# A change to a kernel

A Trainium2 kernel in raw Bass. Each change is traced through the code before it is run; then its result is given, and at the end why.

## The inputs

From the reference program:

~~~python
D_MODEL = 1024
BATCH = 1
SEQ = 1024
DEPTH = 1
GRID_W = 64
CTX_LEN = 256
HEAD_DIM = 64
ATTN_WIDTH = D_MODEL // 2
N_Q_HEADS = ATTN_WIDTH // HEAD_DIM
N_KV_HEADS = N_Q_HEADS // 4
Q_PER_KV = N_Q_HEADS // N_KV_HEADS
KV_WIDTH = N_KV_HEADS * HEAD_DIM
WINDOW = 128
BLOCK = 128
ROPE_BASE = 10000.0
RWKV_WIDTH = D_MODEL // 2
RWKV_HEAD_DIM = 64
RWKV_HEADS = RWKV_WIDTH // RWKV_HEAD_DIM
DECAY_LORA = 32
ICLR_LORA = 32
GATE_LORA = 96
RWKV_IN_WIDTH = 3 * RWKV_WIDTH + DECAY_LORA + ICLR_LORA + GATE_LORA
SHORT_CONV = 3
N_BRANCHES = 2
IN_WIDTH = ATTN_WIDTH + 2 * KV_WIDTH + RWKV_IN_WIDTH + N_BRANCHES * D_MODEL
D_FF = 4 * D_MODEL
N_MOD = 6
NORM_EPS = 1e-6
LNX_EPS = 1e-5 * RWKV_HEAD_DIM
IN_SPLITS = [ATTN_WIDTH, ATTN_WIDTH + KV_WIDTH, ATTN_WIDTH + 2 * KV_WIDTH,
             ATTN_WIDTH + 2 * KV_WIDTH + RWKV_IN_WIDTH]
DEPTH_2 = 2
SGU_HEADS = 4
SGU_HEAD_DIM = 64
SGU_W = SGU_HEADS * SGU_HEAD_DIM
CHUNK = 128
FNET_GROUPS = 4
FNET_GROUP_DIM = 64
V_DIM = 128
def setup_inputs(seed=0):
    out = dict(first_inputs(seed))
    for name, value in second_inputs(seed + 1).items():
        if name != "x":
            out[name + "_2"] = value
    return out
def setup_inputs(seed=0):
    import zlib
    import numpy as np
    out = dict(_drawn_inputs(seed))
    spreads = {}
    factors = {'ctx': 4.329,
     'norm1_g': 3.337,
     'sink': 64.0,
     'decay_w0': 3.139,
     'decay_w2': 3.361,
     'k_k': 8.0,
     'k_a': 2.74,
     'lnx_w': 8.0,
     'lnx_b': 8.0,
     'ctx_2': 7.539,
     'c_ctx_2': 3.0,
     'b_ada_2': 4.355,
     'sgu_norm_2': 8.0,
     'b_sgu_2': 8.0,
     'q_lora_norm_2': 8.0,
     'kv_lora_norm_2': 8.0,
     'q_norm_2': 8.0,
     'k_norm_2': 8.0}
    for name, (base, spread) in spreads.items():
        noise = np.random.default_rng([zlib.crc32(name.encode()), seed]).standard_normal(out[name].shape)
        drawn = base * np.exp(spread * noise) if base else spread * noise
        out[name] = jnp.asarray(drawn.astype(out[name].dtype))
    for name, factor in factors.items():
        out[name] = (out[name] * factor).astype(out[name].dtype)
    return out
~~~

## The kernel

This version passes the check below. Parts that the changes do not touch are left out, as marked.

~~~python
from contextlib import ExitStack
import numpy as np
import concourse.bass as bass
from concourse import mybir
F32 = mybir.dt.float32
I32 = mybir.dt.int32
U32 = mybir.dt.uint32
F32R = mybir.dt.float32r
ALU = mybir.AluOpType
ACT = mybir.ActivationFunctionType
AX = mybir.AxisListType
P = 128
# ... lines 13 to 22 left out
EPS = 1e-6
# ... lines 24 to 31 left out
    def sb(self, name, shape, dt=F32, side="left"):
        return self.stack.enter_context(self.nc.sbuf_tensor(f"{self.name}_{name}", shape, dt, side=side))
    def ps(self, name, shape, dt=F32):
        return self.stack.enter_context(self.nc.psum_tensor(f"{self.name}_{name}", shape, dt))
    def sem(self, name):
        self.sems.append(self.nc.alloc_semaphore(name=f"{self.name}_{name}"))
        return self.sems[-1]
# ... lines 39 to 46 left out
    def __init__(self, eng, sem, i=None, per=0):
        self.eng, self.sem, self.i, self.per, self.n = eng, sem, i, per, 0
# ... lines 49 to 63 left out
        self.parts = 0
    def load(self, eng, *sources):
        self.parts, c = len(sources), 0
# ... lines 67 to 81 left out
        self.both = [s.sb(x, [P, n, kt, P], dt) for x, dt in (("w", F32), ("w_hi", F32R), ("w_lo", F32R))]
# ... lines 83 to 109 left out
    def multiply(self, pe, b, ordinal, rhs, kt, spans, ps, rows=P, ready=None):
        pe.wait_ge(self.split_done[b], ordinal + 1)
        for c, (t0, n) in enumerate(spans):
# ... lines 113 to 131 left out
    W = 512
    BLOCK = 4 * W
    ALL = 6 * D // BLOCK
    def __init__(self, nc, s, ident, conds, w_ada, b_ada, mod, banks, ring=None, part=(0, ALL)):
        self.first, self.BLOCKS = part[0], part[1] - part[0]
        self.LOADS = self.BLOCKS * KT
        self.nc, self.ident, self.conds, self.w_ada, self.b_ada = nc, ident, conds, w_ada, b_ada
# ... lines 139 to 144 left out
        self.rows = s.sb("mod_rows", [P, self.BLOCKS, self.W])
# ... lines 146 to 207 left out
    tiles = [(k, t0, n) for t0, n in CHUNKS for k in range(KT)]
# ... lines 209 to 211 left out
        rows = room[:, 0:TT * D].rearrange("p (t d) -> p t d", t=TT)
        ring = [room[:, (TT + 2 * e) * D:(TT + 2 * e + 2) * D] for e in range(2)] + [
            y[:, 2 * e * D:(2 * e + 2) * D] for e in range(2)]
        more = s.sb("ring", [P, RING - len(ring), 2 * D])
        ring += [more[:, e] for e in range(RING - len(ring))]
        g_rows, g, gain = s.sb("g_rows", [KT, P]), s.sb("g", [P, KT]), s.sb("gain", [P, 2, KT])
        sq, rs, diag = s.sb("sq", [P, D]), s.sb("rs", [P, TT]), s.sb("diag", [P, TT, P])
# ... lines 219 to 222 left out
        squared, mean_done, rooted, inv_done, diag_done = (s.sem("squared"), s.sem("mean"), s.sem("rooted"),
                                                           s.sem("inv"), s.sem("diag"))
# ... lines 225 to 227 left out
        own = [[u for u in range(NU) if (u % 3 == 0) == (e == 0)] for e in range(2)]
# ... lines 229 to 327 left out
    def __init__(self, nc, s, ones, ident, groups, g_vec, ss, bc, work=None):
        self.nc, self.ones, self.ident, self.groups, self.g_vec, self.ss, self.bc = (nc, ones, ident, groups, g_vec,
                                                                                     ss, bc)
# ... lines 331 to 338 left out
        self.work, self.rs = work, s.sb("norm_rs", [P, self.TT])
        self.g_loaded, self.squared, self.added, self.summed, self.mean_done = (
            s.sem("norm_g"), s.sem("norm_squared"), s.sem("norm_added"), s.sem("norm_summed"), s.sem("norm_mean"))
        self.rooted, self.gain_done, self.inv_done, self.spread = (s.sem("norm_rooted"), s.sem("norm_gain"),
                                                                   s.sem("norm_inv"), s.sem("norm_spread"))
# ... lines 344 to 476 left out
        self.nc, self.ident, self.acc, self.gates, self.norm, self.banks = nc, ident, acc, gates, norm, banks
        self.rows = rooms
        assert len(self.rows) == 8
        self.tiles = [(k, t0, n) for t0, n in CHUNKS for k in range(KT)]
        self.loaded, self.turned, self.x_done = s.slots("row", T // P), s.sem("row_turned"), s.sem("x")
# ... lines 482 to 487 left out
        for u, (k, t0, n) in enumerate(self.tiles):
# ... lines 489 to 504 left out
        for u, (k, t0, n) in enumerate(self.tiles):
# ... lines 506 to 516 left out
        rows = s.sb("rows", [P, C // P, D])
        ss, bc, pc = s.ps("ss", [P, 512]), s.ps("bc", [P, 2, 512]), s.ps("pc", [P, C // P, KT, P])
        norm = Norm(nc, s, ones, ident, [(xT, 0, L, xT, None, None)], g_vec, ss, bc)
        side = beside(s, [s.ps("side", [P, 512])[:]])
        row_loaded, turned = s.slots("row"), s.sem("turned")
# ... lines 522 to 566 left out
def add_store(nc, name, ident, xT, acc, gate, out):
    TT = L // P
    with Stage(nc, name) as s:
        rows, res = s.sb("rows", [P, TT, D]), s.sb("res", [P, 4, D])
        gate_row = s.sb("gate_row", [P, D])
        pg, ps = s.ps("pg", [P, D]), s.ps("ps", [P, 3, D])
        row_loaded, gated, gate_ready, turned = (s.slots("row", TT), s.slots("gated"), s.sem("gate_ready"),
                                                 s.sem("turned"))
        spread, done, stored = s.sem("spread"), s.sem("done"), s.slots("stored", 4)
# ... lines 576 to 629 left out
def project_qkv(nc, name, cst, ident, h, w_in, qT, kT, v, spare, ahead):
    NT = 6
    with Stage(nc, name) as s:
# ... lines 633 to 637 left out
        pr = s.ps("pr", [P, 2, 512])
# ... lines 639 to 642 left out
        cos_done, v_done, v_read, chain_sem = s.sem("cos"), s.sem("v"), s.sem("v_read"), s.sem("chain")
# ... lines 644 to 849 left out
def window_attention(nc, name, cst, ident, qT, kT, v, sink, yT, ahead, source):
# ... lines 851 to 863 left out
    def base(n, j):
        return 0 if j == 0 else 1536 - P * len(keys(n, j))
    with Stage(nc, name) as s:
# ... lines 867 to 874 left out
        loaded, ready, s_full, max_done, sums = (s.sem("loaded"), s.sem("ready"), s.sem("s_full"), s.sem("max"),
                                                 s.slots("sums"))
# ... lines 877 to 880 left out
        with nc.Block() as block:
# ... lines 882 to 890 left out
            def _(pe):
                def scores(u):
# ... lines 893 to 899 left out
                    parts = [(0, 256, l0, 256), (1, 1024, l0 + (P if three else 0), 256), (0, 0, c0, C), (1, 1280, c0, C)]
                    if three:
                        parts = [(0, 512, l0 + 256, P)] + parts + [(1, 896, l0, P)]
# ... lines 903 to 923 left out
                def weigh(u):
# ... lines 925 to 929 left out
                    for j in heads:
                        tiles = keys(n, j)
                        first = 0 if j == 0 else 10 - len(tiles)
# ... lines 933 to 954 left out
            def _(act):
                act.wait_ge(ready, 1)
                def exps(u):
# ... lines 958 to 960 left out
                    for j in heads:
                        N, c = P * len(keys(n, j)), base(n, j)
# ... lines 963 to 982 left out
            def _(dve):
# ... lines 984 to 987 left out
                def maxima(u):
# ... lines 989 to 1002 left out
                    for j in heads:
                        N, c = P * len(keys(n, j)), base(n, j)
# ... lines 1005 to 1042 left out
def prepare_recurrence(nc, name, cst, ident, rkv, lora_a, lora_b, k_k, gate_g2, kk, lora_in, g_dram):
    units = [(m, t0, n) for m in range(4) for t0, n in CHUNKS]
    TT = T // P
    first = [m * TT + t0 // P for m, t0, _ in units]
    with Stage(nc, name) as s:
        kvec, g2 = s.sb("kvec", [P, 4]), s.sb("g2", [96, 512])
        pick = s.sb("pick", [P, 2])
        sq, rs = s.sb("sq", [P, 3, 512]), s.sb("rs", [P, 4 * TT, 2])
        hg, gout = s.sb("hg", [96, L]), s.sb("gout", [P, 2, L])
        ss, bc, pg = s.ps("ss", [P, 4 * TT, 2]), s.ps("bc", [P, 3, 512]), s.ps("pg", [P, 2, 2, 512])
        loaded, scaled, squared, summed, picked = (s.sem("loaded"), s.sem("scaled"), s.sem("squared"),
                                                   s.sem("summed"), s.sem("picked"))
        clamped, rooted, inv_done, spread, keys_done = (s.sem("clamped"), s.sem("rooted"), s.sem("inv"),
# ... lines 1056 to 1150 left out
def recurrence(nc, name, eye, masks, reset, lora_w, ka, rkv, kk, lora_in, S, y, w):
# ... lines 1152 to 1154 left out
    PE = Order([("gb",), ("gk",), ("tb",), ("tv",), ("m0",)] + [(x, lv) for lv in range(1, LEVELS) for x in "tx"] +
               [(x, c) for c in cs for x in ("rhs", "u", "y", "s")], [("y", c) for c in cs], CT)
# ... lines 1157 to 1166 left out
    with Stage(nc, name) as s:
# ... lines 1168 to 1188 left out
        with nc.Block() as block:
            @block.tensor
            def _(pe):
# ... lines 1192 to 1204 left out
                def turn(i, final):
                    def done(d, ins):
# ... lines 1207 to 1352 left out
            def _(dve):
# ... lines 1354 to 1368 left out
                def queries(i, ahead, d):
# ... lines 1370 to 1372 left out
                    for q, src in enumerate((kk[:, :, t], rkv[:, 0:4, t])):
                        last = nc.vector.tensor_tensor(b["kr"][:, :, :, q], src.rearrange("p m (h i) -> p m h i", i=RCH),
# ... lines 1375 to 1479 left out
        S = s.sb("S", [P, 2, 4, RCH])
# ... lines 1481 to 1526 left out
def recurrence_outputs(nc, name, cst, ident, rkv, lora_in, iclr_a0, iclr_a2, k_a, r_k, lnx_w, lnx_b, g_dram, y, ya,
                       beside):
    units = [(m, c) for m in range(4) for c in range(2)]
    LNX_EPS = 1e-5 * 64
    NU = len(units)
    with Stage(nc, name) as s:
# ... lines 1533 to 1535 left out
        sq, bon, a = s.sb("sq", [P, 2, 512]), s.sb("bon", [P, 2, 512]), s.sb("a", [P, 2, 512])
        th, yn = s.sb("th", [P, 2, 2, 512]), s.sb("yn", [P, 2, 512])
        pick, rs = s.sb("pick", [P, 2]), s.sb("rs", [P, 4 * NU, 2])
        pm, pb, pa = s.ps("pm", [P, 512]), s.ps("pb", [P, 512]), s.ps("pa", [P, 2, 512])
        ss = s.ps("ss", [P, 4 * NU, 2])
# ... lines 1541 to 1543 left out
        a_done, mean_done, bon_sum, picked = s.sem("a"), s.sem("mean"), s.sem("bon_sum"), s.sem("picked")
        tanh_done, added, affine, squared, summed = (s.sem("tanh"), s.sem("added"), s.sem("affine"), s.sem("squared"),
                                                     s.sem("summed"))
        centred, bon_done, bonus, eps_done, rooted, inv_done = (s.sem("centred"), s.sem("bon"), s.sem("bonus"),
                                                                s.sem("eps"), s.sem("rooted"), s.sem("inv"))
        spread, mixed, done = s.sem("spread"), s.sem("mixed"), s.sem("done")
# ... lines 1550 to 1553 left out
        bc = [pm[:], pb[:], pa[:, 0], pa[:, 1]]
# ... lines 1555 to 1763 left out
def add_gated(nc, *parts):
    def read_out(m, banks):
        for x, gate, t0, n in parts:
            own = flat(x[:, bass.ds(m, 1), 0:n])
            last = nc.vector.scalar_tensor_tensor(own, flat(banks)[:, t0:t0 + n], gate[:, bass.ds(m, 1)], own,
# ... lines 1769 to 1771 left out
class BranchAhead:
    def __init__(self, nc, name, dram, mats):
# ... lines 1774 to 1776 left out
        self.loaded = nc.alloc_semaphore(name=name + "_loaded")
# ... lines 1778 to 1784 left out
    at = {u: q for q, u in enumerate(UNITS)}
# ... lines 1786 to 1789 left out
        rows = s.sb("rows", [P, 4, D])
# ... lines 1791 to 1885 left out
def mlp(nc, name, ones, ident, groups, g_vec, w_up, w_down, xT, gate):
# ... lines 1887 to 1890 left out
    with Stage(nc, name) as s:
        hid = s.sb("hid_hi", [P, KT, L], F32R), s.sb("hid_lo", [P, KT, L], F32R)
        pos, sq = s.sb("pos", [P, 2, L]), s.sb("sq", [P, L])
        ps = s.ps("ps", [P, 2, 2, 512])
        ss, bc = s.ps("ss", [P, 512]), s.ps("bc", [P, 2, 512])
# ... lines 1896 to 1898 left out
        own = s.sb("norm_room", [P, 2, 512])
# ... lines 1900 to 1911 left out
        with nc.Block() as block:
# ... lines 1913 to 1967 left out
            def _(dve):
# ... lines 1969 to 1974 left out
                def up(b, q, i):
# ... lines 1976 to 1978 left out
                    nc.vector.tensor_tensor(sq[:], pos[:, b], pos[:, b], ALU.mult).then_inc(squared[b], 1)
# ... lines 1980 to 1989 left out
SGU_W, FNET_W, Q_LORA, KV_LORA, ROPE_W = 256, 256, 256, 128, 64
NOPE, VD, MH = 128, 128, 4
QK = NOPE + ROPE_W
MIX_F, MIX_Q = 512, 768
def project_mixers(nc, name, ones, ident, groups, sums_of, w_in, tokens, uT, vn, fT, pq, kvr, norm_parts, norm_rs):
    spans = [x for x in CHUNKS if x[0] < tokens]
    rows = tokens // P
# ... lines 1997 to 2000 left out
    with Stage(nc, name) as s:
        h = tuple(s.sb(x, [P, KT, T], F32R, RIGHT) for x in ("h_hi", "h_lo"))
        sq = s.sb("sq", [P, 2, SGU_W])
        ss = s.sb("ss", [P, rows])
        groups = [(*gr[:3], h, *gr[4:]) for gr in groups]
        bank = s.ps("bank", [P, 8, 512])
        ps, pv = bank[:, 0:6].rearrange("p (a c) t -> p a c t", a=2), bank[:, 6:8]
        FIRST = [[bank[:, c] for c in (0, 1, 2)], [bank[:, c] for c in (7, 3, 4)]]
        more = s.sb("more", [P, 2, 2, 512])
# ... lines 2010 to 2020 left out
        v_done, v_read, sums, eps_done, rooted, inv_done = (s.sem("v_done"), s.sem("v_read"), s.sem("sums"),
                                                            s.sem("eps"), s.sem("rooted"), s.sem("inv"))
        with nc.Block() as block:
# ... lines 2024 to 2043 left out
            def _(pe):
# ... lines 2045 to 2075 left out
                for t in range(rows):
                    if t == 1:
                        pe.wait_ge(latents.mean_done, len(norm_parts))
                    if t >= 2:
                        pe.wait_ge(v_read, t - 1)
# ... lines 2081 to 2085 left out
                    mm.then_inc(v_done, 1)
            @block.scalar
            def _(act):
# ... lines 2089 to 2104 left out
                for t in range(rows):
                    act.wait_ge(v_done, t + 1)
                    nc.scalar.activation(vn[:, t], pv[:, t % 2, 0:SGU_W], ACT.Gelu_apprx_tanh).then_inc(v_read, 1)
                for t in range(rows):
                    if t >= 2:
                        act.wait_ge(sums, t - 1)
                    else:
                        act.wait_ge(v_read, t + 1)
                    act.wait_ge(v_read, rows)
# ... lines 2114 to 2116 left out
                nc.scalar.activation(ss[:], ss[:], ACT.Sqrt).then_inc(rooted, 1)
                latents.roots(act)
            @block.vector
            def _(dve):
# ... lines 2121 to 2131 left out
                nc.vector.tensor_scalar(ss[:], ss[:], 1.0 / SGU_W, EPS, ALU.mult, ALU.add).then_inc(eps_done, 1)
                dve.wait_ge(rooted, 1)
                nc.vector.reciprocal(ss[:], ss[:]).then_inc(inv_done, 1)
                latents.inverses(dve)
                dve.wait_ge(inv_done, 1)
# ... lines 2137 to 2139 left out
class LatentNorms:
    def __init__(self, nc, s, ones, ident, parts, rs, sq, ss):
        self.nc, self.ones, self.ident, self.parts, self.rs, self.sq, self.ss = nc, ones, ident, parts, rs, sq, ss
        self.units = [(i, t0, n) for i, (_, _, _, _, spans) in enumerate(parts) for t0, n in spans]
        self.first = [sum(n for _, _, n in self.units[:u]) // P for u in range(len(self.units))]
        TT = sum(n for _, _, n in self.units) // P
        assert TT == rs.shape[1]
        self.of = [[u for u, x in enumerate(self.units) if x[0] == i] for i in range(len(parts))]
        self.ends = [self.first[us[0]] for us in self.of] + [TT]
        self.squared, self.summed, self.mean_done, self.rooted, self.inv_done = (
            s.sem("lat_squared"), s.sem("lat_summed"), s.sem("lat_mean"), s.sem("lat_rooted"), s.sem("lat_inv"))
# ... lines 2151 to 2168 left out
    def means(self, dve):
        dve.wait_ge(self.summed, len(self.units))
        for i, (_, _, width, _, _) in enumerate(self.parts):
            c = slice(self.ends[i], self.ends[i + 1])
            self.nc.vector.tensor_scalar(self.rs[:, c], self.ss[:, c], 1.0 / width, EPS, ALU.mult, ALU.add
                                         ).then_inc(self.mean_done, 1)
    def roots(self, act):
        act.wait_ge(self.mean_done, len(self.parts))
        self.nc.scalar.activation(self.rs[:], self.rs[:], ACT.Sqrt).then_inc(self.rooted, 1)
    def inverses(self, dve):
        dve.wait_ge(self.rooted, 1)
        self.nc.vector.reciprocal(self.rs[:], self.rs[:]).then_inc(self.inv_done, 1)
    def enter(self, s, bc):
        self.bc, self.g = bc, s.sb("norm_g", [P, len(self.parts), 2])
        self.loaded, self.spread, self.done = s.sem("norm_loaded"), s.sem("norm_spread"), s.sem("norm_done")
# ... lines 2184 to 2187 left out
    def spreads(self, pe):
        for u, (_, _, n) in enumerate(self.units):
            if u >= 2:
                pe.wait_ge(self.done, u - 1)
# ... lines 2192 to 2197 left out
    def scale(self, dve):
        dve.wait_ge(self.loaded, 16 * len(self.parts))
        for u, (i, t0, n) in enumerate(self.units):
            dve.wait_ge(self.spread, u + 1)
            for k in range(self.parts[i][1]):
                own = self.parts[i][0][:, k, t0:t0 + n]
                last = self.nc.vector.scalar_tensor_tensor(own, own, self.g[:, i, k:k + 1], self.bc[:, u % 2, 0:n],
                                                           ALU.mult, ALU.mult)
            last.then_inc(self.done, 1)
class TokenGate:
    def __init__(self, nc, s, ident, uT, vn, sgu_norm, w_sgu, b_sgu, tokens, mixT, pT, pz):
        self.nc, self.ident, self.uT, self.vn, self.mixT, self.pT, self.pz = nc, ident, uT, vn, mixT, pT, pz
        self.sources, self.rows = (sgu_norm, w_sgu, b_sgu), tokens // P
# ... lines 2211 to 2213 left out
        self.loaded, self.turned, self.copied, self.mixed, self.z_done, self.done = (
            s.sem("gate_loaded"), s.sem("gate_turned"), s.sem("gate_copied"), s.sem("gate_mixed"), s.sem("gate_z"),
            s.sem("gate_done"))
# ... lines 2217 to 2232 left out
    def mix(self, pe):
        pe.wait_ge(self.copied, 1)
        for t in range(self.rows):
            if t >= 2:
                pe.wait_ge(self.z_done, t - 1)
            for h in range(4):
                r = slice(h % 2 * 64, h % 2 * 64 + 64)
# ... lines 2240 to 2242 left out
    def apply(self, dve):
        dve.wait_ge(self.loaded, 96)
        for t in range(self.rows):
            dve.wait_ge(self.mixed, t + 1)
            for m in range(2):
                last = self.nc.vector.scalar_tensor_tensor(self.z[:, t % 2, m], self.pz[:, t % 2, m * P:(m + 1) * P],
# ... lines 2249 to 2251 left out
            self.nc.vector.tensor_tensor(self.mixT[:, 0:2, t * P:(t + 1) * P], self.z[:, t % 2],
                                         self.uT[:, :, t * P:(t + 1) * P], ALU.mult).then_inc(self.done, 1)
class Fourier:
    def __init__(self, nc, s, cst, fT, seqs, mixT, sines, pz, pm, py, pmid):
        self.nc, self.cst, self.fT, self.mixT, self.sines = nc, cst, fT, mixT, sines
        self.pz, self.pm, self.py, self.pmid = pz, pm, py, pmid
        self.HT = [(t0, n, n // 2, sfx) for t0, n, sfx in seqs]
        self.tiles = [(q, t) for q, (_, _, h, _) in enumerate(self.HT) for t in range(h // P)]
# ... lines 2260 to 2268 left out
    def load(self, sp):
        sp.dma_start(self.d64[:], self.cst["dft64"]).then_inc(self.loaded, 16)
        with self.nc.allow_non_contiguous_dma("a column more than half a row"):
# ... lines 2272 to 2281 left out
        for q, (t0, n, h, _) in enumerate(self.HT):
# ... lines 2283 to 2287 left out
        for q, (t0, n, h, _) in enumerate(self.HT):
# ... lines 2289 to 2344 left out
    def write(self, dve):
        py, sines = self.py, self.sines
        for q, (t0, n, h, _) in enumerate(self.HT):
            dve.wait_ge(self.sines_read, q + 1)
            to = self.mixT[:, 2:4, t0:t0 + n]
            self.nc.vector.tensor_copy(to[:, :, h:h + 1], self.pmid[:, 0:2].unsqueeze(2))
            self.nc.vector.tensor_tensor(to[:, :, 0:h], py[:, 0:4:2, 0:h], sines[:, q, :, 0:h], ALU.add)
            self.nc.vector.tensor_tensor(to[:, :, n - 1:h:-1], py[:, 0:4:2, 1:h], sines[:, q, :, 1:h], ALU.subtract
                                         ).then_inc(self.written, 1)
def gate_and_fourier(nc, name, cst, ident, norms, gate_of, four_of, spare, n_seq, load_ahead):
    with Stage(nc, name) as s:
        bank = s.ps("bank", [P, 8, 512])
        sines = spare[:, 6 * 512:(6 + 2 * n_seq) * 512].rearrange("p (q m t) -> p q m t", q=n_seq, m=2)
        norms.enter(s, bank[:, 1:3])
        gate = TokenGate(nc, s, ident, *gate_of, bank[:, 3], bank[:, 4:6])
        four = Fourier(nc, s, cst, *four_of, sines, bank[:, 6:8], bank[:, 0], bank[:, 1:5], bank[:, 5])
        with nc.Block() as block:
# ... lines 2362 to 2368 left out
            def _(pe):
# ... lines 2370 to 2373 left out
                pe.wait_ge(norms.done, len(norms.units))
# ... lines 2375 to 2388 left out
            def _(pool):
                four.fold_odd(pool)
def heads(nc, name, cst, ident, kv, wv, v_loaded, room_wv, v, keys, queries, spare):
    parts = (keys, queries)
    units = [(j, t0, n, m) for j, part in enumerate(parts) for t0, n in part[6] for m in range(MH // 2)]
    W = 512
    N = len(units)
    part_end = [sum(1 for x in units if x[0] <= j) for j in range(2)]
# ... lines 2397 to 2405 stand in the diff
        return sum(x in turning for x in turns[:r])
    with Stage(nc, name) as s:
        s.sems.append(v_loaded)
        s.stack.callback(room_wv.close)
        wn = [s.sb(f"wn{j}", [P, parts[j][1], MH, P]) for j in range(2)]
        wr = s.sb("wr", [P, queries[1], 2, P])
        g, gr = s.sb("g", [P, 2]), s.sb("gr", [P, 2])
# ... lines 2413 to 2427 stand in the diff
        mean_done, rooted, inv_done, spread, done = (s.sem("mean"), s.sem("rooted"), s.sem("inv"), s.sem("spread"),
                                                     s.sem("done"))
        chain_sem = s.sem("chain")
        K_LOADS, Q_LOADS = 4 + MH, 3 + 2 * MH
        with nc.Block() as block:
            @block.sync
            def _(sp):
                for j, (part, loaded) in enumerate(zip(parts, (k_loaded, q_loaded))):
                    for h in range(MH):
                        sp.dma_start(wn[j][:, :, h], part[2](h)).then_inc(loaded, 16)
                    if part[3] is not None:
                        for h in range(MH):
                            sp.dma_start(wr[:, :, h // 2, h % 2 * 64:h % 2 * 64 + 64], part[3](h)).then_inc(loaded, 16)
                    with nc.allow_non_contiguous_dma("vectors into columns"):
                        sp.dma_start(g[:, j:j + 1], part[5][0:NOPE].rearrange("(p k) -> p k", k=1)
                                     ).then_inc(loaded, 16)
                        for h in range(2):
                            sp.dma_start(gr[h * 64:h * 64 + 64, j:j + 1],
                                         part[5][NOPE:QK].rearrange("(p k) -> p k", k=1)).then_inc(loaded, 16)
                    if j == 0:
                        sp.dma_start(rot[:], cst["rot2"]).then_inc(k_loaded, 16)
                        for i, t0 in enumerate(tables):
                            sp.dma_start(cos[:, i], cst["cos2"][:, t0:t0 + W]).then_inc(tables_loaded, 16)
                            sp.dma_start(sin[:, i], cst["sin2"][:, t0:t0 + W]).then_inc(tables_loaded, 16)
            @block.tensor
            def _(pe):
                pe.wait_ge(v_loaded, 16)
                for t in range(T // P):
                    if t >= 2:
                        pe.wait_ge(v_read, t - 1)
                    nc.tensor.matmul(pr[:, t % 2], kv[:, 0, t * P:(t + 1) * P], wv[:].rearrange("p h c -> p (h c)"),
                                     start=True, stop=True).then_inc(v_done, 1)
                def pr_free(r):
                    if r < 2:
                        pe.wait_ge(v_read, T // P)
# ... lines 2463 to 2466 left out
                def project_unit(u):
                    j, t0, n, m = units[u]
                    latent, kt = parts[j][:2]
# ... lines 2470 to 2472 left out
                    for h in range(2):
                        for k in range(kt):
                            mm = nc.tensor.matmul(pn[:, u % 2, h, 0:n], wn[j][:, k, 2 * m + h],
                                                  latent[:, k, t0:t0 + n], start=(k == 0), stop=(k == kt - 1))
                    mm.then_inc(nope_done, 1)
                    if projected(u):
                        r = turns.index(u)
                        pr_free(r)
                        for k in range(kt):
                            mm = nc.tensor.matmul(pr[:, r % 2, 0:n], wr[:, k, m], latent[:, k, t0:t0 + n],
                                                  start=(k == 0), stop=(k == kt - 1))
                        mm.then_inc(rope_done, 1)
                def turn(u):
                    n, r = units[u][2], turns.index(u)
                    if not projected(u):
                        pr_free(r)
                    pe.wait_ge(scaled, r + 1)
                    nc.tensor.matmul(pr[:, r % 2, 0:n], rot[:], raw[:, r % 2, 0:n], start=True, stop=True
# ... lines 2491 to 2521 stand in the diff
                for u in range(N):
                    if u + 1 < N:
                        project_unit(u + 1)
                    sums(u)
                    if u in turning:
                        turn(u)
# ... lines 2528 to 2539 stand in the diff
                    act.wait_ge(v_done, t + 1)
                    nc.scalar.activation(v[:, t], pr[:, t % 2], ACT.Copy).then_inc(v_read, 1)
                for u, (j, t0, n, m) in enumerate(units):
                    if u == part_end[0] + 2:
                        roots(act, 0)
                    act.wait_ge(q_loaded if j else k_loaded, 16 * (Q_LOADS if j else K_LOADS))
                    nope, rope = parts[j][7:9]
                    act.wait_ge(kept, u + 1)
                    if u >= 2:
                        act.wait_ge(summed, u - 1)
                    nc.scalar.activation(sq[:, u % 2, :, 0:n], nope[:, 2 * m:2 * m + 2, t0:t0 + n], ACT.Square)
                    r = turns.index(u) if u in turns else None
                    if projected(u):
                        act.wait_ge(rope_done, u - part_end[0] + 1)
                        src = pr[:, r % 2, 0:n]
                    else:
                        src = parts[j][4][:, t0:t0 + n]
                    nc.scalar.activation(sqr[:, u % 2, 0:n], src, ACT.Square).then_inc(squared, 1)
                    if r is not None:
                        if u not in turning:
                            to = rope[:, m, t0:t0 + n]
                        else:
                            to = raw[:, r % 2, 0:n]
                            if r >= 2 and turning_before(r - 1):
                                act.wait_ge(rope_out, turning_before(r - 1))
                        nc.scalar.activation(to, src, ACT.Copy, scale=gr[:, j:j + 1]).then_inc(scaled, 1)
# ... lines 2566 to 2580 stand in the diff
                    dve.wait_ge(nope_done, u + 1)
                    nc.vector.tensor_copy(parts[j][7][:, 2 * m:2 * m + 2, t0:t0 + n], pn[:, u % 2, :, 0:n]
# ... lines 2583 to 2594 stand in the diff
                        keep(u + 1)
                    if u == part_end[0]:
                        means(0)
                    if u == part_end[0] + 3:
                        inverses(0)
                    if u in turning:
                        q, r = turning.index(u), turns.index(u)
                        dve.wait_ge(turned, q + 1)
                        if q >= 2:
                            dve.wait_ge(rope_out, q - 1)
                        nc.vector.tensor_tensor(side[:, q % 2, 0:n], pr[:, r % 2, 0:n], sin[:, t0 // W, 0:n], ALU.mult
                                                ).then_inc(side_done, 1)
                means(1)
                dve.wait_ge(rope_out, len(turning))
                dve.wait_ge(scaled, len(turns))
                dve.wait_ge(k_loaded, 16 * K_LOADS)
                dve.wait_ge(q_loaded, 16 * Q_LOADS)
                for i, u in enumerate(order):
                    j, t0, n, m = units[u]
                    if i == 1:
                        inverses(1)
                    nope, rope = parts[j][7:9]
                    dve.wait_ge(spread, i + 1)
                    own = nope[:, 2 * m:2 * m + 2, t0:t0 + n]
                    nc.vector.scalar_tensor_tensor(own, own, g[:, j:j + 1], pn[:, i % 2, :, 0:n], ALU.mult, ALU.mult)
                    src = rope[:, m if parts[j][4] is None else 0, t0:t0 + n]
                    nc.vector.tensor_tensor(rope[:, m, t0:t0 + n], src, pr[:, i % 2, 0:n], ALU.mult).then_inc(done, 1)
            @block.gpsimd
            def _(pool):
                chain = Chain(pool, chain_sem)
                pool.wait_ge(tables_loaded, 32 * len(tables))
                for q, u in enumerate(turning):
                    j, t0, n, m = units[u]
                    own = raw[:, turns.index(u) % 2, 0:n]
                    pool.wait_ge(turned, q + 1)
                    chain(nc.gpsimd.tensor_tensor(own, own, cos[:, t0 // W, 0:n], ALU.mult))
                    pool.wait_ge(side_done, q + 1)
                    nc.gpsimd.tensor_tensor(parts[j][8][:, m, t0:t0 + n], own, side[:, q % 2, 0:n], ALU.add
                                            ).then_inc(rope_out, 1)
def attend(nc, name, ident, q_nope, q_rope, k_nope, k_rope, v, q0, blocks, k0, mixT, ahead=None, source=None):
# ... lines 2635 to 2639 left out
    SC = QK ** -0.5
    PAIRS = [(n, hp) for n in range(blocks) for hp in range(MH // 2)]
    heads = (0, 1)
    with Stage(nc, name) as s:
# ... lines 2644 to 2649 left out
        lead_full, s_full, max_done, sums = s.slots("lead_full"), s.slots("s_full"), s.slots("max"), s.slots("sums")
# ... lines 2651 to 2653 left out
        with nc.Block() as block:
            @block.sync
            def _(sp):
                if ahead is not None:
                    ahead.load(sp, source)
            @block.gpsimd
            def _(pool):
                if ahead is not None:
                    ahead.split(pool)
            @block.tensor
            def _(pe):
# ... lines 2665 to 2668 left out
                def scores(u):
                    n, hp = PAIRS[u]
                    t = slice(q0 + n * P, q0 + (n + 1) * P)
# ... lines 2672 to 2677 left out
                    for c, w in key_spans:
                        for j in heads:
                            r = slice(j * 64, j * 64 + 64)
# ... lines 2681 to 2733 left out
            def _(dve):
# ... lines 2735 to 2757 left out
                for u in range(len(PAIRS)):
# ... lines 2759 to 2763 left out
                    for j in heads:
                        dve.wait_ge(sums[j], u + 1)
                        x = u % 2 * 2 + j
                        chain(nc.vector.reciprocal(inv[:, x:x + 1], total[:, j:j + 1]))
# ... lines 2768 to 2778 left out
def first_mixers(nc, cst, ident, ones, a, scratch, mod, next_mod, branches):
    w_in = a["w_in"][0]
    c_rw = WQ + 2 * WKV
    def sb(stack, name, shape, dt=F32):
        return stack.enter_context(nc.sbuf_tensor(name, shape, dt))
    y = branches.enter_context(nc.sbuf_tensor("y", [P, 4, L], F32, side=RIGHT))
    with ExitStack() as recur:
        lora_in = sb(recur, "lora_in", [65, T])
        rkv = sb(recur, "rkv", [P, 12, T])
        with ExitStack() as with_h:
            lora_a, lora_b = flat(y[:])[:, 0:T], flat(y[:])[0:32, T:2 * T]
            h = sb(with_h, "h_hi", [P, KT, T], F32R), sb(with_h, "h_lo", [P, KT, T], F32R)
            first_norm(nc, "first", ident, a["x"][0], a["ctx"][0], a["norm1_g"][0], (a["c"][0], a["c_ctx"]),
# ... lines 2792 to 2815 left out
    def sb(stack, name, shape, dt=F32):
        return stack.enter_context(nc.sbuf_tensor(name, shape, dt))
# ... lines 2818 to 2831 left out
E_N, FE = 16, 512
FT = FE // P
def choose_tokens(nc, name, ones, ident, norm_groups, w_router, groups, idx, gain, quarter_idx, h_dram, acc_dram,
# ... lines 2835 to 2842 left out
    A, B, X = slice(0, 32), slice(32, 64), slice(64, 96)
    with Stage(nc, name) as s:
# ... lines 2845 to 2850 left out
        first, ahead = s.sb("first", [P, E_N]), s.sb("ahead", [P, E_N])
# ... lines 2852 to 2869 left out
        with nc.Block() as block:
# ... lines 2871 to 2957 left out
            def _(dve):
# ... lines 2959 to 2996 left out
                for part, (t0, _) in zip((A, B, X), SPANS):
                    to = lists[part, :, ::-1] if part == B else lists[part]
# ... lines 2999 to 3043 left out
def run_experts(nc, name, ident, groups, idx, gain, quarter_idx, h_dram, acc_dram, raw_up, w_down):
# ... lines 3045 to 3053 left out
    with Stage(nc, name) as s:
# ... lines 3055 to 3074 left out
        with nc.Block() as block:
# ... lines 3076 to 3094 left out
            def _(pool):
# ... lines 3096 to 3104 left out
                def scatter(e):
# ... lines 3106 to 3109 left out
                    for n in range(NG):
                        to, y, own = (quarters, ys4, quarter_idx) if n else (acc_dram, ys, idx[:, 0])
# ... lines 3112 to 3266 left out
            def _(dve):
# ... lines 3268 to 3289 left out
                def hidden(e):
                    dve.wait_ge(silu_done, e + 1)
                    last = nc.vector.tensor_tensor(hid[:, 0:FE], act_g[:, 0:FE], pU[:], ALU.mult)
                    if NG == 2:
                        last = nc.vector.tensor_tensor(hid[:, FE:FE + P], act_g[:, FE:FE + P], pC[:, P:2 * P], ALU.mult)
# ... lines 3295 to 3321 left out
def second_layer(nc, cst, ident, ones, a, scratch, layer, before, mod, next_mod, xT, cT):
# ... lines 3323 to 3326 left out
    def sb(stack, name, shape, dt=F32, side="left"):
        return stack.enter_context(nc.sbuf_tensor(nm + name, shape, dt, side=side))
    w_in, w_uq, w_ukv = a["w_in_2"][layer], a["w_uq_2"][layer], a["w_ukv_2"][layer]
    with ExitStack() as mixing:
# ... lines 3331 to 3366 left out
        parts = [(xT, col(mod, 2), 0, L)] + ([] if last else [(cT, col(mod, 2, 1), L, C)])
# ... lines 3368 to 3388 left out
        def sb(name, shape):
            return stack.enter_context(nc.sbuf_tensor(name, shape, F32))
# ... lines 3391 to 3407 left out
def constants():
# ... lines 3409 to 3412 left out
    row, col = pos // 64, pos % 64
# ... lines 3414 to 3475 left out
~~~

## The check

Each version is built for the chip and then run in the instruction-level simulator with its race detector on. The run must end, and the outputs must be finite and agree with the reference within bounds. A version can fail by a data race, a semaphore race, a deadlock, NaN or inf, wrong values, a read of memory that it has not written, or a refusal by the build. The simulator fills memory that was never written with NaN and refuses most reads of bytes that still belong to an earlier tile.

## Change 1, to the kernel above

~~~diff
--- before.py
+++ after.py
@@ -2397,9 +2397,13 @@
     turns = [u for u, (j, _, _, m) in enumerate(units) if parts[j][4] is None or m == 0]
     turning = [u for u in turns if units[u][1] < L]
     order = [u if parts[units[u][0]][4] is None else u ^ 1 for u in range(N)]
-    first = [sum(x[2] for x in units[:u]) // P for u in range(N)]
-    columns = [0] + [sum(x[2] for x in units[:e]) // P for e in part_end]
+    base = [2 * (u - (part_end[0] if units[u][0] else 0)) for u in range(N)]
+    QUARTERS = range(4)
+    MOST = max(part_end[0], N - part_end[0])
+    assert units[0][2] == W and units[part_end[0]][2] == W
     tables = [t0 for t0, _ in LAT]
+    def part_ends(u):
+        return u + 1 in part_end
     def projected(u):
         return parts[units[u][0]][3] is not None
     def turning_before(r):
@@ -2413,15 +2417,16 @@
         cos, sin, rot = s.sb("cos", [P, 2, W]), s.sb("sin", [P, 2, W]), s.sb("rot", [P, P])
         raw, side = s.sb("raw", [P, 2, W]), s.sb("side", [P, 2, W])
         sqr = s.sb("sqr", [P, 2, W])
-        pick = s.sb("pick", [P, 4, 2])
+        pick = s.sb("pick", [P, 3, 66])
         sq = spare[:, 0:4 * W].rearrange("p (a b t) -> p a b t", a=2, b=2)
-        rs = s.sb("rs", [P, columns[2], 2])
+        rs, couples = s.sb("rs", [P, 2, P]), s.sb("couples", [P, MOST, P])
         bank = s.ps("bank", [P, 8, 512])
         pn = bank[:, 0:4].rearrange("p (a h) t -> p a h t", a=2)
         pr = bank[:, 4:6]
-        ss = [bank[:, 6 + j, 0:2 * (columns[j + 1] - columns[j])].rearrange("p (c h) -> p c h", h=2) for j in range(2)]
+        ss = [bank[:, 6 + j, 0:P] for j in range(2)]
         k_loaded, q_loaded, tables_loaded = s.sem("k_loaded"), s.sem("q_loaded"), s.sem("tables")
-        v_done, v_read, picked = s.sem("v_done"), s.sem("v_read"), s.sem("picked")
+        v_done, v_read, cleared, picked = s.sem("v_done"), s.sem("v_read"), s.sem("cleared"), s.sem("picked")
+        coupled = s.sem("coupled")
         nope_done, rope_done, squared, kept = s.sem("nope"), s.sem("rope"), s.sem("squared"), s.sem("kept")
         summed, scaled, turned, side_done, rope_out = (s.sem("summed"), s.sem("scaled"), s.sem("turned"),
                                                        s.sem("side"), s.sem("rope_out"))
@@ -2491,31 +2496,32 @@
                                      ).then_inc(turned, 1)
                 def sums(u):
                     j, _, n, _ = units[u]
+                    w, r = n // 4, base[u]
                     pe.wait_ge(squared, u + 1)
-                    for c in range(n // P):
-                        t = slice(c * P, (c + 1) * P)
-                        for i, (x, p) in enumerate(((sq[:, u % 2, 0, t], 0), (sq[:, u % 2, 1, t], 1),
-                                                    (sqr[:, u % 2, t], 3 - j))):
-                            mm = nc.tensor.matmul(ss[j][:, first[u] - columns[j] + c], x, pick[:, p], start=(i == 0),
-                                                  stop=(i == 2))
+                    for i, (x, row, p) in enumerate(((sq[:, u % 2, 0], r, 0), (sq[:, u % 2, 1], r + 1, 0),
+                                                     (sqr[:, u % 2], r, 2 - j))):
+                        for c in QUARTERS:
+                            mm = nc.tensor.matmul(ss[j][32 * c:32 * c + 32, 0:w], pick[:, p, 32 - row:64 - row],
+                                                  x[:, c * w:(c + 1) * w], start=(r + i == 0),
+                                                  stop=(part_ends(u) and i == 2), tile_position=(0, 32 * c))
                     mm.then_inc(summed, 1)
                 def put_back(j):
                     pe.wait_ge(inv_done, j + 1)
                     for i in range(part_end[0] if j else 0, part_end[j]):
                         u = order[i]
-                        n = units[u][2]
+                        w, r = units[u][2] // 4, base[u]
                         if i >= 2:
                             pe.wait_ge(done, i - 1)
-                        for h in range(2):
-                            for c in range(n // P):
-                                nc.tensor.matmul(pn[:, i % 2, h, c * P:(c + 1) * P],
-                                                 rs[:, first[u] + c, h:h + 1].to_broadcast([P, P]), ident,
-                                                 start=True, stop=True)
-                        for c in range(n // P):
-                            for h in range(2):
-                                mm = nc.tensor.matmul(pr[h * 64:h * 64 + 64, i % 2, c * P:(c + 1) * P],
-                                                      rs[:, first[u] + c, h:h + 1].to_broadcast([P, 64]), ident,
-                                                      start=True, stop=True, tile_position=(0, h * 64))
+                        for step in QUARTERS:
+                            for b, to in enumerate((pn[:, i % 2, 0], pn[:, i % 2, 1], pr[:, i % 2])):
+                                c = (step + b) % 4
+                                q = slice(32 * c, 32 * c + 32)
+                                if b < 2:
+                                    rows = ident[q, 32 * c + r + b:32 * c + r + b + 1].to_broadcast([32, P])
+                                else:
+                                    rows = couples[q, r // 2]
+                                mm = nc.tensor.matmul(to[:, c * w:(c + 1) * w], rows, rs[q, j, 0:w], start=True,
+                                                      stop=True)
                         mm.then_inc(spread, 1)
                 pe.wait_ge(picked, 1)
                 project_unit(0)
@@ -2528,12 +2534,12 @@
                 pe.wait_ge(kept, N)
                 pe.wait_ge(side_done, len(turning))
                 pe.wait_ge(scaled, len(turns))
+                pe.wait_ge(coupled, 4)
                 put_back(0)
                 put_back(1)
             def roots(act, j):
                 act.wait_ge(mean_done, j + 1)
-                own = rs[:, columns[j]:columns[j + 1]]
-                nc.scalar.activation(own, own, ACT.Sqrt).then_inc(rooted, 1)
+                nc.scalar.activation(rs[:, j], rs[:, j], ACT.Sqrt).then_inc(rooted, 1)
             @block.scalar
             def _(act):
                 for t in range(T // P):
@@ -2566,15 +2572,17 @@
                 roots(act, 1)
             @block.vector
             def _(dve):
-                nc.vector.memset(pick[:, 0, 0:1], 1.0)
-                nc.vector.memset(pick[:, 0, 1:2], 0.0)
-                nc.vector.memset(pick[:, 1, 0:1], 0.0)
-                nc.vector.memset(pick[:, 1, 1:2], 1.0)
-                nc.vector.memset(pick[0:64, 2, 0:1], 1.0)
-                nc.vector.memset(pick[64:P, 2, 0:1], 0.0)
-                nc.vector.memset(pick[0:64, 2, 1:2], 0.0)
-                nc.vector.memset(pick[64:P, 2, 1:2], 1.0)
-                nc.vector.memset(pick[:, 3], 0.5).then_inc(picked, 1)
+                nc.vector.memset(pick[:], 0.0).then_inc(cleared, 1)
+                dve.wait_ge(cleared, 1)
+                nc.vector.memset(pick[:, 0, 32:33], 1.0)
+                nc.vector.memset(pick[0:64, 1, 32:33], 1.0)
+                nc.vector.memset(pick[64:P, 1, 33:34], 1.0)
+                nc.vector.memset(pick[:, 2, 32:34], 0.5).then_inc(picked, 1)
+                for c in QUARTERS:
+                    q = slice(32 * c, 32 * c + 32)
+                    nc.vector.tensor_copy(couples[q].rearrange("p a (h i) -> p (a h) i", h=2),
+                                          ident[q, 32 * c:32 * c + 2 * MOST].unsqueeze(2).to_broadcast([32, 2 * MOST, 64])
+                                          ).then_inc(coupled, 1)
                 dve.wait_ge(tables_loaded, 32 * len(tables))
                 def keep(u):
                     j, t0, n, m = units[u]
@@ -2583,12 +2591,10 @@
                                           ).then_inc(kept, 1)
                 def means(j):
                     dve.wait_ge(summed, part_end[j])
-                    nc.vector.tensor_scalar(rs[:, columns[j]:columns[j + 1]], ss[j], 1.0 / QK, EPS, ALU.mult, ALU.add
-                                            ).then_inc(mean_done, 1)
+                    nc.vector.tensor_scalar(rs[:, j], ss[j], 1.0 / QK, EPS, ALU.mult, ALU.add).then_inc(mean_done, 1)
                 def inverses(j):
                     dve.wait_ge(rooted, j + 1)
-                    own = rs[:, columns[j]:columns[j + 1]]
-                    nc.vector.reciprocal(own, own).then_inc(inv_done, 1)
+                    nc.vector.reciprocal(rs[:, j], rs[:, j]).then_inc(inv_done, 1)
                 keep(0)
                 for u, (j, t0, n, m) in enumerate(units):
                     if u + 1 < N:
~~~

### Trace

1. Hunks in order.
 - Hunk 1: `first`/`columns` become `base`, `QUARTERS`, `MOST`, an assert and `part_ends`.
 - Hunk 2: `pick` becomes [P,3,66], `rs` [P,2,P], and `couples` [P,MOST,P] is new. `ss[j]` becomes bank 6+j columns 0:128. Semaphores `cleared` and `coupled` are new.
 - Hunk 3: `sums` now puts 32-partition outputs in four quadrants of bank 6+j. `put_back` reads 32-row slices of `ident`, `couples` and `rs`, and writes `pn` and `pr`.
 - Hunk 4: PE waits `coupled` for 4, and `roots` takes `rs[:, j]`.
 - Hunk 5: the memsets of `pick` change and four copies fill `couples`.
 - Hunk 6: `means` and `inverses` use `rs[:, j]`.

2. Base numbers. `tables` and CHUNKS suggest key spans of 512, 512 and 256 over T=1280, with two `m` each. That gives six key units with base 0,2,..,10. Queries restart at 0 because `part_end[0]` is subtracted. With MOST=6 the largest row is 11, inside a quadrant of 32. The assert makes each part's first unit 512 wide.

3. Does the slice of `pick` pick the right row? Width is (64-row)-(32-row)=32.
 - Row 0: slice 32:64, and the one in column 32 lands at output row 0.
 - Row 5: slice 27:59, and column 32 lands at 5.
 - Row 11: slice 21:53, landing at 11.
 - The rope term uses r: column 32 lands at r and column 33 at r+1. For r=10 the slice is 22:54, which holds both.
 - p=`2 - j`: keys take plane 2, with 0.5 in both columns (old plane 3). Queries take plane 1, split by 64 partitions (old plane 2).
 The meaning is kept.

4. Accumulation bits. `start=(r + i == 0)` is true only for the part's first unit at i=0, once for each c. Per the Trainium skill's PSUM page, such a matmul clears the bank over the quadrants it writes. Quadrant c is cleared by its own first matmul, so c=1 does not disturb c=0. With w=128 that matmul writes all 128 columns on 32 rows, so every has_written bit there is set. All later matmuls add, with zeros on foreign rows. A 256-wide unit has w=64 and adds only to columns 0:64; columns 64:128 of its rows keep zero. Could a middle start wipe partial sums? At u=3, r=6 and r+i is 6, 7 or 8, so no start occurs. At u=`part_end[0]` the start goes to bank 7, not bank 6.

5. Unused rows. They hold 0, so the mean is EPS, the root is 1e-3 and the inverse is 1000. All are finite, and a selection by zero gives 0. `means` reads exactly the 128 by 128 words written in step 4, so nothing unwritten is read.

6. Does `means(0)` meet a PE write in its bank? It waits `summed >= part_end[0]`, raised by the last matmul of each unit. Later sums write bank 7, projections write banks 0 to 5. No writer of bank 6 remains. `means(1)` waits `part_end[1]`, which is N.

7. Column tiles in `sums`: K=128, M=32, `tile_position=(0, 32 * c)`, output starting at 0, 32, 64 or 96. The position equals the output's start partition, which is the required match. Different column tiles write different quadrants of one bank, which is allowed.

8. `put_back` arithmetic. For b<2 the stationary operand is `ident[q, 32c+r+b]` repeated; its only nonzero row is local r+b, so the output is `rs[32c+r+b, j, t]` on all 128 partitions at columns c*w+t. `sums` stored x[:, c*w+t] of head b there. For b=2, `couples[32c+k, a, h*64+i] = ident[32c+k, 32c+2a+h]` gives head h's row r+h on partitions h*64.. . With r//2=a this agrees. The last unit with w=64 covers 4*64=256 columns.

9. Row tiles in `put_back`: are two row tiles in one bank at once? Order of (bank,c): A(pn0,0), B(pn1,1), C(pr,2), D(pn0,1), E(pn1,2), F(pr,3), G(pn0,2), H(pn1,3), I(pr,0), then (pn0,3), (pn1,0), (pr,1). D shares row group 1 with B, issued after A. E shares group 2 with C, after B. F has a fresh group, but starts after E in program order, and E follows C on group 2. G follows E, later than D. The tensor page says matmuls start and end in program order, so each bank's prior writer should have ended its stream ahead. The next unit uses the other `i % 2` banks. The PSUM page still asks for software synchronisation between row tiles of one bank, and there is no semaphore here; the order rests on row-group occupancy. This remains a residual doubt, not a demonstrated overlap.

10. Row tile 96 without an explicit `tile_position`. Both `rows` and `rs[q, ...]` start at partition 32c and the output at 0, so (32c,0) is the legal position. Whether the builder infers 96 is not visible; the skill only says the position must match. The operands agree with each other: 32 by 128 and 32 by w. This is a second residual doubt.

11. `pick` writes. `memset(pick[:])` increments `cleared`, and DVE waits 1 before overwriting. The last memset raises `picked`; the earlier three precede it on the strict FIFO vector queue and touch disjoint bytes. PE waits `picked` before any `sums`. The old code used the same single increment, and the VectorE page's drain between operations supports it.

12. `couples` writes: four copies, each on 32 partitions at a quadrant start. Output merges (a h) with steps 128 and 64, so 12 by 64 with step 64; input is 12 columns with a zero-step inner dim. Columns 32c..32c+12 stay under 128. Each raises `coupled`; PE waits 4 before the first `put_back` reads it. Nobody rewrites it. `ident` is ready on entry, since PE used it already and it comes from an earlier stage.

13. `rs` chain for j: DVE mean, `mean_done`, ACT root, `rooted`, DVE reciprocal, `inv_done`, PE wait j+1. Halves j=0 and j=1 are disjoint. `inverses(1)` runs at i=1 of the scale loop, after spread 1. PE needs it only after part 0, whose `done` increments continue past it, so no cycle arises.

14. Freeing `pn`/`pr`: waits on `kept`, `side_done`, `scaled` remain, and `done >= i-1` guards reuse. `spread` is on the last matmul, (pr, c=1); completion in program order covers the others. The unscaled rope source is in SBUF.

15. Space: `couples` adds 3072 bytes, `rs` a little over 700, `pick` 760. The growth is under 5 KiB, and the total cannot be formed from the printed lines.

16. Weighing. Selection, accumulation, ranges and waits all close. What stays open is the builder's handling of row position 96, the row tiles sharing a bank, and space; none is shown to fail. The riskiest new access is the `put_back` write into `to[:, c * w:(c + 1) * w]` from rotating row tiles, closed by `c = (step + b) % 4` with in-order matmuls. The forecast is a pass.

Verdict before the run: it passes the check (chance of passing: 75 in 100).

### Result

The version failed with a data race.

~~~text
PsumBankConflict: PSUM bank conflict (core 0): PE WRITE(l0_heads_bank) and the earlier PE WRITE(l0_heads_bank) both use PSUM bank 0, partitions 0-31, and nothing orders them: the earlier instruction is PE instruction #17392 and engine PE is only synchronized with PE instructions through #17367. PSUM collision: two Tensor Engine matmuls from different row tiles (stationary operands at SBUF partitions 0 and 32, tiling mode 32x128) write the same PSUM bank quadrant (partitions 0-127 and 0-127) without ordering. The PE array runs different row tiles of one tiling mode concurrently; on trn2 this is NRT error 1004 (PSUM_COLLISION) at 4 or more fp32 columns per matmul and silently wrong sums at 1-2 columns.
Prior Instruction I-21533 :  PE Matmult wait:S[l0_heads_inv]>=1 out=[dt.float32@l0_heads_bank_set:[[4096, 128], [1, 128]]] in=[dt.float32@l0_heads_rs_set:[[256, 32], [1, 128]], dt.float32@ident_set+2:[[128, 32], [0, 128]]] start_tensor_calc=True stop_tensor_calc=True tile_size=(32, 128) tile_position=(0, 0) 
Current Instruction I-21536 :  PE Matmult out=[dt.float32@l0_heads_bank_set+128:[[4096, 128], [1, 128]]] in=[dt.float32@l0_heads_rs_set+8192:[[256, 32], [1, 128]], dt.float32@ident_set+4130:[[128, 32], [0, 128]]] start_tensor_calc=True stop_tensor_calc=True tile_size=(32, 128) tile_position=(32, 0) 
~~~

## Trying a fix

Step 9 found it. I-21533 (`step` 0, `b` 0) and I-21536 (`step` 1, `b` 0) write bank 0 from row tiles 0 and 32, columns 0 and 128; `ident` offsets 2 and 4130 give `r` = 2. PE is synchronized only through #17367. Each step must wait for its predecessor.

~~~diff
--- before.py
+++ after.py
@@ -2427,5 +2427,5 @@
         k_loaded, q_loaded, tables_loaded = s.sem("k_loaded"), s.sem("q_loaded"), s.sem("tables")
         v_done, v_read, cleared, picked = s.sem("v_done"), s.sem("v_read"), s.sem("cleared"), s.sem("picked")
-        coupled = s.sem("coupled")
+        coupled, placed = s.sem("coupled"), s.sem("placed")
         nope_done, rope_done, squared, kept = s.sem("nope"), s.sem("rope"), s.sem("squared"), s.sem("kept")
         summed, scaled, turned, side_done, rope_out = (s.sem("summed"), s.sem("scaled"), s.sem("turned"),
@@ -2514,4 +2514,6 @@
                             pe.wait_ge(done, i - 1)
                         for step in QUARTERS:
+                            if step:
+                                pe.wait_ge(placed, 3 * i + step)
                             for b, to in enumerate((pn[:, i % 2, 0], pn[:, i % 2, 1], pr[:, i % 2])):
                                 c = (step + b) % 4
@@ -2523,4 +2525,6 @@
                                 mm = nc.tensor.matmul(to[:, c * w:(c + 1) * w], rows, rs[q, j, 0:w], start=True,
                                                       stop=True)
+                            if step < 3:
+                                mm.then_inc(placed, 1)
                         mm.then_inc(spread, 1)
                 pe.wait_ge(picked, 1)
~~~

Each step writes three banks, and the next starts after its last matmul completes. Three increments per unit make the count `3 * i + step`, continuing through `put_back(1)`. Each wait asks only for increments on matmuls that PE issued before it, in order, so neither a deadlock nor a semaphore race arises. Reuse of banks two units later stays behind `done`. The risks are one more semaphore and a later fault, since the run stopped at the start of `put_back`; the selection arithmetic recounts correctly. Chance of passing: 86 in 100.

The patched version passed the check.

The run confirms that the added waits clear the conflict and that row position 96 builds; the patched version was not run on a chip. The patch cures the fault but orders more than needed: bank 0's write at `step` 1 also waits for the writes of `b` 1 and 2, giving up overlap between steps. "Each step must wait for its predecessor" is too strong: separate banks per row tile would also serve.

## Why change 1 failed

The rule comes from the PSUM page of the Trainium skill: matmuls of different row tiles may not write one bank quadrant at the same time, and software must order them. Before the change, `put_back` used all 128 partitions of `rs` and `ident`, so its matmuls had one row tile and queue order was enough. The skill measured error 1004 for such writes on trn2, so the hazard is the chip's. How far this rotation overlaps there was not run.

The trace in hindsight. Step 9 listed the very pair, A and D, and the skill's demand for synchronisation, then let it go: "the order rests on row-group occupancy". D shares a row group with B, not with A, so B's occupancy gives no completion of A. Nor does in-order start and end say that A's writes are over when D's begin.

Step 16 then called the access "closed by `c = (step + b) % 4`", although that line only changes the order: over the four steps each bank still receives all four row tiles, because the destination bank follows `b` and not `c`.

Step 10's doubt is settled: the patched version keeps the same operands for all four c, and it built and passed. Step 11 leaned on the drain, which the skill says is not a visibility fence.

To carry over. When a change splits matmul operands over row tiles, such as those at partitions 0, 32, 64 and 96, list (bank, output quadrants, row tile, tiling mode) for each write: writes from two row tiles of one tiling mode into one bank quadrant need a wait or an explicit drain between them or separate banks, and rotating the issue order is no substitute.
